# A change to a kernel

A Trainium2 kernel in raw Bass. Each change is traced through the code before it is run; then its result is given, and at the end why.

## The inputs

From the reference program:

~~~python
D_MODEL = 1024
BATCH = 1
SEQ = 1024
DEPTH = 1
D_MIX = D_MODEL
HEAD_DIM = 64
D_HYENA = D_MIX // 2
D_FOURIER = D_MIX - D_HYENA
N_HYENA_HEADS = D_HYENA // HEAD_DIM
N_FOURIER_GROUPS = D_FOURIER // HEAD_DIM
N_MIX_HEADS = N_HYENA_HEADS + N_FOURIER_GROUPS
D_IN_PROJ = 3 * D_HYENA + D_FOURIER
SHORT_CONV = 3
FILTER_EMB = 33
FILTER_BANDS = (FILTER_EMB - 1) // 2
FILTER_ORDER = 64
N_INNER_MLPS = 2
DECAY_FAST_PCT = 0.3
DECAY_SLOW_PCT = 1.5
DECAY_TARGET = 1e-2
N_GROUPS = 4
EXPERTS_PER_GROUP = 8
N_EXPERTS = N_GROUPS * EXPERTS_PER_GROUP
TOP_K = 2
D_EXPERT = D_MODEL // 2
MOE_BLOCK = 128
EPS = 1e-6
CHUNK = 64
BAND_CHUNKS = 9
ATTN_HEADS = 8
ATTN_WIDTH = ATTN_HEADS * HEAD_DIM
POOL_WINDOWS = (2, 4, 8, 16)
POOL_GROUPS = len(POOL_WINDOWS)
POOL_WIDTH = D_MODEL // 2
POOL_GROUP_DIM = POOL_WIDTH // POOL_GROUPS
MAX_REL_DIST = 256
N_REL = 2 * MAX_REL_DIST + 1
D_FF = 2816
CONV_WIDTH = 3
N_BRANCH = 2
_drawn_inputs = setup_inputs
def setup_inputs(seed=0):
    out = dict(first_inputs(seed))
    for name, value in second_inputs(seed + 1).items():
        if name != "x":
            out[name + "_2"] = value
    return out
def setup_inputs(seed=0):
    import zlib
    import numpy as np
    out = dict(_drawn_inputs(seed))
    spreads = {}
    factors = {'f_b_in': 3.695,
     'f_freq': 3.945,
     'b_group': 5.377,
     'b_router': 4.203,
     'b_gate_2': 8.0,
     'rel_bias_2': 6.346,
     'conv_b_2': 6.838}
    for name, (base, spread) in spreads.items():
        noise = np.random.default_rng([zlib.crc32(name.encode()), seed]).standard_normal(out[name].shape)
        drawn = base * np.exp(spread * noise) if base else spread * noise
        out[name] = jnp.asarray(drawn.astype(out[name].dtype))
    for name, factor in factors.items():
        out[name] = (out[name] * factor).astype(out[name].dtype)
    return out
~~~

## The kernel

This version passes the check below. Parts that the changes do not touch are left out, as marked.

~~~python
from contextlib import ExitStack, contextmanager
import numpy as np
import concourse.bass as bass
from concourse import mybir
ALU = mybir.AluOpType
ACT = mybir.ActivationFunctionType
AX_X = mybir.AxisListType.X
F32 = mybir.dt.float32
I32 = mybir.dt.int32
F32R = mybir.dt.float32r
P = 128
SEQ = 1024
D = 1024
TT = SEQ // P
KT = D // P
BANK = 512
EPS = 1e-6
D_HYENA = 512
# ... lines 19 to 24 stand in the diff
HALF = SEQ // 2
JT = HALF // P
TWO_PI = 2.0 * np.pi
QUART = HALF // 2
# ... lines 29 to 61 left out
KEYS = BAND + CHUNK
KEY_TILES = KEYS // P
REL = 256
EXT = P + KEYS - 1
WINDOWS = (2, 4, 8, 16)
D_FF = 2816
FT = D_FF // P
# ... lines 69 to 82 left out
def col(params, name, i, rows=P):
    at, n = COLS[name]
# ... lines 85 to 88 left out
        self.sem = sem
# ... lines 90 to 103 left out
class SplitRing:
# ... lines 105 to 116 left out
    def load(self, engine, s, use, source, first=False):
# ... lines 118 to 120 left out
    def high(self, act, s, use, first=False):
# ... lines 122 to 124 left out
        self.nc.scalar.activation(self.high_part[:, s], self.place(s, use), ACT.Copy).then_inc(self.high_done[s], 1)
# ... lines 126 to 133 left out
class WideProduct:
    def __init__(self, nc, m, mem, name, xT, weight, raw, raw_in, ps):
        def sb(part, shape):
            return mem.enter_context(nc.sbuf_tensor(f"{name}_{part}", shape, F32R))
        self.nc, self.xT, self.weight, self.raw, self.ps = nc, xT, weight, raw, ps
# ... lines 139 to 149 left out
    def weight_high(self, act, k):
        act.wait_ge(self.raw_in[k], 16)
        self.nc.scalar.activation(self.w[0][:, k, :], self.raw[k], ACT.Copy).then_inc(self.w_high, 1)
# ... lines 153 to 181 left out
def quarter_rows(A, n, a):
    rows = A["half_tables"][n, a * 2 * P:(a + 1) * 2 * P, 0:QUART]
# ... lines 184 to 212 left out
def project_first(nc, m, A, hT, filt):
    with ExitStack() as mem:
        sem = m.sem
# ... lines 216 to 222 left out
        ps = mem.enter_context(nc.psum_tensor("proj_ps", [P, PAIRS, 2, BANK], F32))
# ... lines 224 to 232 left out
        squares = filt.lag_sum[:, 0:2, :].rearrange("p h c -> p (h c)")
        sums, rms, rstd = (mem.enter_context(nc.sbuf_tensor(f"norm1_{part}", [P, TT], F32)) for part in ("sums", "rms", "rstd"))
# ... lines 235 to 238 left out
        rstd_done = sem("norm1_rstd_done")
# ... lines 240 to 248 left out
        def _(sp):
# ... lines 250 to 271 left out
            for par in range(2):
                for phase in range(2):
                    at = 4 * par + 2 * phase
                    rows = A["decay"][par * HALF:(par + 1) * HALF, :].rearrange("(a p s) c -> p s a c", p=P, s=2)
                    sp.dma_start(filt.decay[:, at:at + 2, :], rows[:, phase, :, :]).then_inc(filt.decay_in, 16)
# ... lines 277 to 283 left out
        def _(pe):
# ... lines 285 to 312 left out
            def taps(n):
# ... lines 314 to 318 left out
                rows = slice(n % 2 * F_ORDER, (n % 2 + 1) * F_ORDER)
# ... lines 320 to 351 left out
        def _(act):
            def leave(t):
                act.wait_ge(full_done, t + 1)
                nc.scalar.activation(hT[0][:, :, t * P:(t + 1) * P], full[:, t % 2, :, :], ACT.Copy).then_inc(high_done, 1)
            act.wait_ge(m.eps_set, 1)
            for t in range(TT):
# ... lines 358 to 360 left out
                nc.scalar.activation(squares, x[:, t, :], ACT.Square, accum_out=sums[:, t:t + 1]).then_inc(summed, 1)
# ... lines 362 to 392 left out
        def _(pool):
# ... lines 394 to 399 left out
            for t in range(TT):
                pool.wait_ge(high_done, t + 1)
                here = slice(t * P, (t + 1) * P)
# ... lines 403 to 411 left out
        def _(dve):
# ... lines 413 to 450 left out
            nc.vector.memset(m.eps[:], EPS).then_inc(m.eps_set, 1)
            dve.wait_ge(params_in, 16)
            for t in range(TT):
                dve.wait_ge(rms_done, t + 1)
                nc.vector.reciprocal(rstd[:, t:t + 1], rms[:, t:t + 1]).then_inc(rstd_done, 1)
                dve.wait_ge(rstd_done, t + 1)
                if t >= 2:
                    dve.wait_ge(turned, t - 1)
                nc.vector.tensor_scalar(scaled[:, t % 2, :], x[:, t, :], rstd[:, t:t + 1], None, ALU.mult).then_inc(scaled_done, 1)
# ... lines 460 to 465 left out
            for c in range(COUNT):
# ... lines 467 to 470 left out
                if c >= 3 * HT:
# ... lines 472 to 475 left out
                    if c == SIZE_AFTER + 1:
                        dve.wait_ge(filt.size_mm, 1)
                        at, n = COLS["f_bias"]
                        nc.vector.reciprocal(m.inv_size[:], filter_ps[:, 0, 0:HT])
# ... lines 480 to 499 left out
def transform_mixes(nc, m, A, filt):
    with ExitStack() as mem:
        def sb(name, shape, dt=F32):
            return mem.enter_context(nc.sbuf_tensor(name, shape, dt))
        sem = m.sem
        SLOTS = 4
        pair = sb("pair", [P, 2 * P])
        znat = sb("znat", [P, 2 * JT, D_HYENA])
        U = sb("U", [P, 2, 2, JT, BANK])
        folded = sb("folded", [P, 2, HT, 2, QUART])
# ... lines 510 to 516 stand in the diff
        even_part = flat[:, 0:4 * SEQ].rearrange("p (g f c) -> p g f c", g=2, c=BANK)
        odd_part = folded[:].rearrange("p a h q n -> p a (h q n)").rearrange("p g (f c) -> p g f c", c=BANK)
        V = flat.rearrange("p (g r f c) -> p g r f c", g=2, r=4, c=BANK)
# ... lines 520 to 526 stand in the diff
        lag_sum, lag_dif, spec_table = filt.lag_sum, filt.lag_dif, filt.table
        lag_neg = chan[:, 0, :, :, :].rearrange("p a h n -> p a (h n)").rearrange("p a (b n) -> p a b n", b=2)
        spec_even = chan[:, 1, :, :, :].rearrange("p a h n -> p a (h n)").rearrange("p a (b n) -> p (a b) n", b=2)
        spec_later = znat[:, 0:2, :]
# ... lines 531 to 547 left out
        mid_kept = sem("mid_kept")
# ... lines 549 to 554 stand in the diff
        mixed = sem("mix_mixed")
# ... lines 556 to 558 left out
        rstd_done = sem("head_rstd_done")
        rstd_high_done = sem("head_rstd_high_done")
        rstd_split = sem("head_rstd_split")
        spread_mm = sem("head_spread_mm")
        normed = sem("head_normed0")
# ... lines 564 to 567 left out
        SQUARED = tuple(range(HT, KT)) + tuple(range(HT))
        block = mem.enter_context(nc.Block())
        def table_tile(n):
# ... lines 571 to 577 left out
            return A["back_tables"][par, trig, f * P:(f + 1) * P, h * QUART:(h + 1) * QUART]
        def place(n):
            here = table[:, n % SLOTS, :]
            if n >= BACK:
                return here[:, 0:QUART]
            return here.rearrange("p (s f) -> p s f", s=2) if n < DFT else here
# ... lines 584 to 588 left out
        def _(sp):
            for n in range(N_TILES):
                if n >= SLOTS:
                    sp.wait_ge(tab_used, n - SLOTS + 1)
                sp.dma_start(place(n), table_tile(n)).then_inc(tab_in[n % SLOTS], 16)
# ... lines 594 to 603 stand in the diff
        @block.tensor
        def _(pe):
# ... lines 606 to 700 left out
            for f in range(2):
                pe.wait_ge(v_done, f + 1)
                for h in range(2):
                    for par in range(2):
                        for trig in range(2):
                            n = BACK + f * 8 + h * 4 + par * 2 + trig
                            arrived(n)
                            for phase in range(2):
                                at = (2 * phase + par) * P
                                for c in range(HT):
                                    last = nc.tensor.matmul(ps[:, HT * h + c, at:at + P],
                                                            V[:, trig, par + 2 * phase, f, c * P:(c + 1) * P],
                                                            table[:, n % SLOTS, phase:QUART:2],
                                                            start=(f == 0 and par == 0 and trig == 0 and phase == 0),
                                                            stop=(f == 1 and par == 1 and trig == 1 and phase == 1))
                            last.then_inc(tab_used, 1)
# ... lines 717 to 739 stand in the diff
        def _(act):
            def keep_chan(n):
                act.wait_ge(chan_mm, n + 1)
                par, a = n // 2, n % 2
                nc.scalar.activation(chan[:, par, a, :, :].rearrange("p (b c) n -> p b (c n)", b=2),
                                     ps[:, 2 * a:2 * a + 2, :], ACT.Copy).then_inc(chan_kept, 1)
            for n in range(2 * JT):
                act.wait_ge(z_turned, n + 1)
                nc.scalar.activation(znat[:, n, :], ps[:, n % 4, :], ACT.Copy).then_inc(z_kept, 1)
            for g in range(4):
# ... lines 750 to 753 left out
                nc.scalar.activation(later[:, g % 2], ps[:, at:at + 2, :], ACT.Copy).then_inc(later_kept, 1)
            act.wait_ge(filt.lags_done, 2 * JT)
            for trig, data in enumerate((lag_sum, lag_dif)):
                nc.scalar.activation(lag_neg[:, trig, :, :], data[:, 2 * JT - 2:2 * JT, :], ACT.Copy, scale=-1.0) \
                    .then_inc(neg_done, 1)
            for trig in range(2):
# ... lines 760 to 762 left out
                nc.scalar.activation(spec_later, ps[:, 2:4, :], ACT.Copy).then_inc(spec_later_kept, 1)
# ... lines 764 to 769 left out
            for i in range(2):
                nc.scalar.activation(mids[:, i, :], ps[:, 4, 0:HT], ACT.Copy, scale=float((1 - 2 * i) / np.sqrt(SEQ * HEAD))).then_inc(mid_kept, 1)
            act.wait_ge(mid_kept, 2)
            act.wait_ge(tab_used, DFT + 4)
            for c in range(HT):
                for i in range(2):
                    nc.scalar.activation(four_low[:, c, i:HALF:2], ps[:, 4 + c, i:HALF:2], ACT.Identity,
                                         bias=mids[:, i, c:c + 1]).then_inc(four_kept, 1)
            act.wait_ge(tab_used, DFT + 8)
            nc.scalar.activation(four_high, ps[:, 0:4, :], ACT.Copy).then_inc(four_kept, 1)
            def square(h, c):
# ... lines 781 to 812 stand in the diff
            for trig, op in enumerate((ALU.add, ALU.subtract)):
                last = nc.gpsimd.tensor_tensor(folded[:, trig, :, 0, 1:QUART], given[:, :, 2:HALF:2],
# ... lines 815 to 821 left out
        def _(dve):
# ... lines 823 to 825 left out
            for g in range(4):
                par, trig = g // 2, g % 2
                dve.wait_ge(later_kept, g + 1)
                here, other = ps[:, 4 * (g % 2):4 * (g % 2) + 2, :], later[:, g % 2]
                into = odd_part if par else even_part
                nc.vector.tensor_tensor(into[:, trig, 0:2, :], here, other, ALU.add)
                if par:
                    nc.vector.tensor_tensor(into[:, 1 - trig, 2:4, :], here, other, ALU.subtract).then_inc(split_done, 1)
                else:
                    first, second = (other, here) if trig else (here, other)
# ... lines 836 to 883 left out
            for h in range(2):
                dve.wait_ge(tab_used, BACK + 8 + 4 * (h + 1))
                for c in range(HT):
                    x0 = by_residue(c, h)
# ... lines 888 to 907 stand in the diff
            return mem.enter_context(nc.sbuf_tensor(name, shape, dt))
        sem = m.sem
        router = m.router
        sb("head_area", [P, 4 * SEQ])
        spread_r, rstd, rstd_high, rstd_rest = m.head_spread_r, m.head_rstd, m.head_rstd_high, m.head_rstd_rest
        LATER = (slice(QUART, BANK), slice(BANK, SEQ))
        w_high = sb("w_out_high", [P, KT, D], F32R)
        w_rest = sb("w_out_rest", [P, KT, D], F32R)
        x_high = sb("mix_high", [P, 2, KT, P], F32R)
        x_rest = sb("mix_rest", [P, 2, KT, P], F32R)
        sums = sb("norm2_sums", [P, TT])
# ... lines 919 to 923 left out
        squares = raw[:, 4, :]
        g_row = raw[:, 5, :]
        ps_w = mem.enter_context(nc.psum_tensor("w_out_ps", [P, 2, 2, BANK], F32))
        ps_t = mem.enter_context(nc.psum_tensor("norm2_ps", [P, 2, BANK], F32))
        ps_l = mem.enter_context(nc.psum_tensor("logit_ps", [P, BANK], F32))
        ps_m = mem.enter_context(nc.psum_tensor("head_mean_ps", [P, BANK], F32))
# ... lines 930 to 933 left out
        spread_banks = (ps_t[:, 0, :], ps_t[:, 1, :], ps_m[:], ps_l[:])
        g_in = sem("norm2_gamma_in")
        rstd_done = sem("head_rstd_done2")
        rstd_high_done = sem("head_rstd_high_done2")
        rstd_split = sem("head_rstd_split2")
        spread_mm = sem("head_spread_mm2")
        normed = sem("head_normed")
# ... lines 941 to 987 left out
                                    g_col[:].unsqueeze(2).to_broadcast([P, KT, NL]), ALU.mult).then_inc(router_scaled, 1)
        @block.tensor
        def _(pe):
            def across(i, first):
                here = LATER[i]
                if i:
                    pe.wait_ge(rstd_split, 1)
                for c in range(first, first + 4):
# ... lines 996 to 1005 stand in the diff
                    pe.wait_ge(added, t - 1)
                for k in range(KT):
                    if t == 0:
                        pe.wait_ge(w_rest_done, k + 1)
                    elif t == 1:
                        if k == 1:
                            across(0, 4)
                        if k == 3:
                            across(1, 0)
                        if k == 5:
                            across(1, 4)
                    elif k == KT // 2:
                        if t == 2:
                            logits_across(0)
                        turn(t - 1)
                    for half in range(2):
                        cols = slice(half * BANK, (half + 1) * BANK)
# ... lines 1023 to 1025 left out
            def turn(t):
                pe.wait_ge(added, t + 1)
                if t:
                    pe.wait_ge(hT_done, t)
                else:
                    pe.wait_ge(normed, 2 * KT)
                for k in range(KT):
                    last = nc.tensor.transpose(ps_t[:, k // 4, k % 4 * P:(k % 4 + 1) * P], m.res[:, t, k:D:KT], m.ident[:])
                last.then_inc(turned, 1)
            def logits_across(t):
                pe.wait_ge(hT_done, t + 1)
                if t == 0:
                    pe.wait_ge(normed, 2 * KT)
                    pe.wait_ge(router_scaled, 1)
                else:
                    pe.wait_ge(logitT_kept, t)
                H = P // 2
# ... lines 1043 to 1046 left out
            def logits(t):
                pe.wait_ge(logitT_kept, t + 1)
                if t == 0:
                    pe.wait_ge(pick_done, 1)
                    pe.wait_ge(normed, 2 * KT)
                else:
                    pe.wait_ge(logit_out, t)
                nc.tensor.matmul(ps_l[:, t * NL:(t + 1) * NL], logitT[:], router_pick[:], start=True, stop=True) \
                    .then_inc(router.logit_mm, 1)
            tile_product(0)
            across(0, 0)
# ... lines 1058 to 1068 left out
        def _(act):
            def weight_high(k):
                act.wait_ge(m.w_out_in[k], 16)
                nc.scalar.activation(w_high[:, k, :], raw[:, k, :], ACT.Copy).then_inc(w_high_done, 1)
            def tile_high(t):
                if t >= 2:
                    act.wait_ge(normed, KT if t < TT // 2 else 2 * KT)
                    act.wait_ge(tile_done, t - 1)
                nc.scalar.activation(x_high[:, t % 2, :, :], m.mixT[:, :, t * P:(t + 1) * P], ACT.Copy).then_inc(x_high_done, 1)
            def norm(t):
                act.wait_ge(added, t + 1)
# ... lines 1080 to 1083 left out
                nc.scalar.activation(squares, m.res[:, t, :], ACT.Square, accum_out=sums[:, t:t + 1]).then_inc(tile_squared, 1)
                act.wait_ge(tile_squared, t + 1)
                nc.scalar.activation(rms[:, t:t + 1], sums[:, t:t + 1], ACT.Sqrt, bias=m.eps[:], scale=1.0 / D) \
                    .then_inc(tile_rms, 1)
            def keep(t):
# ... lines 1089 to 1091 left out
                nc.scalar.activation(hT[:, t % 2, :, :].rearrange("p (b k) c -> p b (k c)", b=2), ps_t[:], ACT.Copy) \
                    .then_inc(hT_done, 1)
            def keep_logits(t):
# ... lines 1095 to 1097 left out
                nc.scalar.activation(logitT[:], ps_m[:, 0:P], ACT.Copy).then_inc(logitT_kept, 1)
            weight_high(0)
            tile_high(0)
            for k in range(1, KT):
# ... lines 1102 to 1108 stand in the diff
                norm(t)
# ... lines 1110 to 1115 left out
        def _(dve):
            def weight_rest(k):
                dve.wait_ge(w_high_done, k + 1)
                nc.vector.tensor_tensor(w_rest[:, k, :], raw[:, k, :], w_high[:, k, :].bitcast(F32), ALU.subtract) \
                    .then_inc(w_rest_done, 1)
            def head_normed(i):
                here = LATER[i]
                for c in range(KT):
                    dve.wait_ge(spread_mm, i * KT + c + 1)
                    nc.vector.scalar_tensor_tensor(out=m.mixT[:, c, here], in0=m.mixT[:, c, here],
                                                   scalar=col(m.params, "mix_g", c),
                                                   in1=spread_banks[c % 4][:, 0:here.stop - here.start],
                                                   op0=ALU.mult, op1=ALU.mult).then_inc(normed, 1)
            def tile_rest(t):
                dve.wait_ge(x_high_done, t + 1)
                nc.vector.tensor_tensor(x_rest[:, t % 2, :, :], m.mixT[:, :, t * P:(t + 1) * P],
# ... lines 1132 to 1137 left out
            def reciprocal_root(t):
                dve.wait_ge(tile_rms, t + 1)
                nc.vector.reciprocal(norm_rstd[:, t:t + 1], rms[:, t:t + 1]).then_inc(tile_rstd, 1)
# ... lines 1141 to 1153 left out
            weight_rest(0)
# ... lines 1155 to 1164 stand in the diff
            dve.wait_ge(m.x_in, 16 * TT)
            dve.wait_ge(g_in, 16)
            def take_logits(t):
                dve.wait_ge(router.logit_mm, t + 1)
# ... lines 1169 to 1176 left out
            for t in range(TT):
                if t == 2:
                    dve.wait_ge(router.loaded, 112)
                    for slot in range(2):
                        nc.vector.tensor_scalar(router.place[:, slot, :], router.tokens[:], -float(NOWHERE), None, ALU.add)
# ... lines 1182 to 1192 left out
def first_mixer(nc, m, A):
    m.w_out_in = [m.sem(f"w_out_in{k}") for k in range(KT)]
    at = nc.sbuf_base + -nc.sbuf_base % 32 + ExpertWeights.FIRST[0] * UNIT * 4
    m.early_raw = nc.alloc_sbuf_tensor_at("expert_early_raw", [P, len(ExpertWeights.FIRST), UNIT], F32, offset=at)
# ... lines 1197 to 1206 stand in the diff
                    filt = Filter(nc, m, mem)
# ... lines 1208 to 1210 left out
class Router:
    def __init__(self, nc, m, mem):
        def sb(name, shape, dt=F32):
            return mem.enter_context(nc.sbuf_tensor(name, shape, dt))
        self.b = sb("router_b", [P, NL])
        self.before = sb("before", [P, P])
# ... lines 1217 to 1221 left out
        self.tokens = sb("token_ids", [P, TT])
# ... lines 1223 to 1227 left out
    def load(self, sp, A):
# ... lines 1229 to 1235 left out
        sp.dma_start(self.tokens[:], A["token_ids"]).then_inc(self.loaded, 16)
# ... lines 1237 to 1289 left out
class Rows:
    SLOTS = 3
    def __init__(self, nc, m, mem):
        self.nc, self.m = nc, m
        self.data = mem.enter_context(nc.sbuf_tensor("rows", [CAP, self.SLOTS, D], F32))
# ... lines 1295 to 1299 left out
def route(nc, m, A, router, weights, rows):
    with ExitStack() as mem:
        def sb(name, shape, dt=F32):
            return mem.enter_context(nc.sbuf_tensor(name, shape, dt))
        sem = m.sem
        before, idx, limits, ps = router.before, router.idx, router.limits, router.ps
# ... lines 1306 to 1319 left out
        both = sb("both", [P, TT, EXPERTS])
        paired = sb("paired", [P, EXPERTS, TT + 1])
        going_on = sb("going_on", [P, EXPERTS, TT + 1])
        earlier = sb("earlier", [P, EXPERTS, TT + 1])
# ... lines 1324 to 1339 left out
        placed_w = nc.alloc_sbuf_tensor_at("placed_weights", [P, 2, TT, listed_blocks], F32,
                                           offset=nc.sbuf_base + -nc.sbuf_base % 32)
# ... lines 1342 to 1363 left out
        def _(sp):
# ... lines 1365 to 1369 left out
            sp.wait_ge(rows.landed[0], 16)
# ... lines 1371 to 1393 left out
        def _(pool):
# ... lines 1395 to 1397 left out
            nc.gpsimd.memset(rows.data[:], 0.0).then_inc(rows.blank, 1)
            pool.wait_ge(rows.blank, 1)
# ... lines 1400 to 1517 left out
def experts(nc, m, A, weights, taken):
    with ExitStack() as mem:
        def sb(name, shape, dt=F32):
            return mem.enter_context(nc.sbuf_tensor(name, shape, dt))
        sem = m.sem
# ... lines 1523 to 1525 left out
        rows, rows_in = taken.data, taken.landed
# ... lines 1527 to 1582 left out
        def x_high_part(act):
            nc.scalar.activation(x_high[:], ps_x[:, :, 0:CAP], ACT.Copy).then_inc(x_high_done, 1)
# ... lines 1585 to 1587 left out
        def hid_high_part(act):
            nc.scalar.activation(hid_high[:], ps_hid[:, :, 0:CAP], ACT.Copy).then_inc(hid_high_done, 1)
# ... lines 1590 to 1592 left out
        def left(act, s, w):
            nc.scalar.activation(y[:, s, 0:BANK], ps_y[0:CAP, 0, :], ACT.Copy, scale=w).then_inc(y_left, 1)
# ... lines 1595 to 1862 left out
def mixture(nc, m, A):
    with ExitStack() as mem:
        with ExitStack() as places:
            weights = ExpertWeights(nc, m, places, A)
            weights.add_parts(nc, places)
            rows = Rows(nc, m, places)
# ... lines 1869 to 1874 left out
    at = QKVU_COLS[kind] + c * P
    return A["w_in_2"][0].rearrange("(k p) n -> p k n", p=P)[:, :, at:at + P]
def project_second(nc, m, A, hT):
    with ExitStack() as mem:
        sem = m.sem
# ... lines 1880 to 1887 left out
        squares, gamma_row = m.attT[:, 0, :], m.gamma_row[:]
        final_row, final_in = m.final_row[:], m.final_in
        stats = mem.enter_context(nc.sbuf_tensor("norm3_stats", [P, 7, TT], F32))
        totals, rms, rstd = ([stats[:, 2 * i + n, :] for n in range(2)] for i in range(3))
        squared = [sem(f"{name}_squared") for name in ("final", "norm3")]
        rms_done = [sem(f"{name}_rms_done") for name in ("final", "norm3")]
        rstd_done = [sem(f"{name}_rstd_done") for name in ("final", "norm3")]
        normed = sem("final_normed")
# ... lines 1896 to 1905 left out
        sums = place[:, 5 * D:5 * D + 2 * LONG].rearrange("p (n c) -> p n c", n=2)
        m.bias = place[:, 2 * D:2 * D + HEADS * KEYS].rearrange("p (h k) -> p h k", h=HEADS)
# ... lines 1908 to 1911 left out
        ps = mem.enter_context(nc.psum_tensor("qkvu_ps", [P, 4, 2, BANK], F32))
# ... lines 1913 to 1922 left out
        tiles = [job for job in jobs if job[0] != "g"]
# ... lines 1924 to 1928 left out
        def bank(j, half):
# ... lines 1930 to 1938 left out
        def _(sp):
            for t in range(2, TT):
                m.combined_rows.load(sp, t)
            for t in range(TT):
                sp.wait_ge(normed, t + 1)
# ... lines 1944 to 1960 left out
            for h in range(HEADS):
                rows = bass.AP(tensor=m.bias_rows.tensor, offset=h * P * EXT + P - 1, ap=[[EXT - 1, P], [1, KEYS]])
                sp.dma_start(m.bias[:, h, :], rows).then_inc(bias_in, 16)
        @block.tensor
        def _(pe):
# ... lines 1966 to 2014 left out
            for kk in range(KT // 2):
                n = len(tiles) + kk
                ring.arrived(pe, n % S, n // S)
                for t in range(TT):
                    here = slice(t * P, (t + 1) * P)
# ... lines 2020 to 2165 left out
def band_attention(nc, m, A):
    with ExitStack() as mem:
        def sb(name, shape, dt=F32):
            return mem.enter_context(nc.sbuf_tensor(name, shape, dt))
        sem = m.sem
# ... lines 2171 to 2210 left out
        def _(pe):
            def scores(n):
# ... lines 2213 to 2217 left out
                for at in range(0, width, BANK):
                    n_keys = min(BANK, width - at)
                    for h in range(2):
                        rows = slice(HEAD * h, HEAD * (h + 1))
# ... lines 2222 to 2259 left out
        def _(act):
            def exponent(n, h):
                width = key_tiles(ITEMS[n][0]) * P
                act.wait_ge(ntop_done, 2 * n + h + 1)
                nc.scalar.activation(score[:, n % R, h, 0:width], score[:, n % R, h, 0:width], ACT.Exp,
                                     bias=ntop[:, n, h:h + 1], accum_out=total[:, n, h:h + 1]).then_inc(exp_done, 1)
# ... lines 2266 to 2319 left out
        def sb(name, shape, dt=F32):
            return mem.enter_context(nc.sbuf_tensor(name, shape, dt))
        sem = m.sem
# ... lines 2323 to 2466 left out
        def sb(part, shape):
            return mem.enter_context(nc.sbuf_tensor(f"{name}_{part}", shape, F32))
        self.res = res
        self.squares = sb("squares", [P, D])
        self.sums = sb("sums", [P, TT])
        self.rms = sb("rms", [P, TT])
        self.rstd = sb("rstd", [P, TT])
# ... lines 2474 to 2479 left out
        self.rstd_done = m.sem(f"{name}_rstd_done")
# ... lines 2481 to 2490 left out
    def vector_part(self, nc, dve, m, t, ps, res_in=None):
# ... lines 2492 to 2507 left out
def mix_output(nc, m, A, raw, blocks, up):
    with ExitStack() as mem:
        sem = m.sem
        norm = PostNorm(nc, m, mem, "mix_post", m.res)
        ps = mem.enter_context(nc.psum_tensor("w_o_ps", [P, 2, 2, BANK], F32))
        ps_t = mem.enter_context(nc.psum_tensor("norm4_ps", [P, 2, KT, P], F32))
        wide = WideProduct(nc, m, mem, "w_o", m.mixT, A["w_o_2"][0], raw, m.w_o_in, ps)
        sums, rms, rstd = (mem.enter_context(nc.sbuf_tensor(f"norm4_{part}", [P, TT], F32)) for part in ("sums", "rms", "rstd"))
# ... lines 2516 to 2518 left out
        rstd_done = sem("norm4_rstd_done")
# ... lines 2520 to 2577 left out
        def _(dve):
            H = KT // 2
            at, _ = COLS["norm_ffn_pre_2"]
            gamma = m.params[:, at:at + KT].unsqueeze(2).to_broadcast([P, KT, P])
            def normed(t):
# ... lines 2583 to 2621 left out
class TokenBlocks:
    ORDER = B11, B21, T2, T1, T3, T4, B22 = range(7)
    def __init__(self, nc, m, mem):
        self.nc, self.m = nc, m
        H = KT // 2
# ... lines 2627 to 2634 left out
    def place(self, given, plain, mixed):
        H = KT // 2
        if given in (self.T1, self.T2, self.T3):
            return mixed[:, (self.T1, self.T2, self.T3).index(given)]
        k, tokens = {self.B11: (0, 0), self.B21: (H, 0), self.T4: (0, BANK), self.B22: (H, BANK)}[given]
# ... lines 2640 to 2663 left out
def ffn_up(nc, m, A, blocks, up, pieces):
    with ExitStack() as mem:
        def sb(name, shape, dt=F32):
            return mem.enter_context(nc.sbuf_tensor(name, shape, dt))
        sem = m.sem
        H = KT // 2
        SLOTS = 10
# ... lines 2671 to 2674 left out
        sums = flat[:, 4 * D:6 * D].rearrange("p (n k c) -> p n k c", n=4, k=H)
# ... lines 2676 to 2684 left out
        ps = mem.enter_context(nc.psum_tensor("up_ps", [P, 8, BANK], F32))
# ... lines 2686 to 2875 left out
class DownPieces:
    SLOTS = 3
# ... lines 2878 to 2889 left out
        sem = m.sem
# ... lines 2891 to 2899 left out
        ps = mem.enter_context(nc.psum_tensor("down_ps", [P, QUAD, 2, BANK], F32))
# ... lines 2901 to 3016 left out
def second_block(nc, m, A, section):
    m.res_dram = nc.dram_tensor("residual", (SEQ, D), F32).ap()
    m.prod_dram = nc.dram_tensor("gated_products", (FT, P, SEQ), F32).ap()
    m.bias_rows = nc.dram_tensor("bias_rows", (HEADS, P, EXT), F32).ap()
    with ExitStack() as mem:
        mem.enter_context(nc.sbuf_tensor("mixT2_room", [P, KT, SEQ], F32))
        m.mixT = m.mixT2
        with ExitStack() as mem2:
            def sb(name, shape, dt=F32):
                return mem2.enter_context(nc.sbuf_tensor(name, shape, dt))
# ... lines 3027 to 3033 left out
            with nc.sbuf_tensor("v", [P, TT, ATT], F32) as m.v:
                m.ring_high_at = nc.sbuf_base + -nc.sbuf_base % 32
                with nc.sbuf_tensor("qkvu_w_room", [P, 4, KT, P], F32):
# ... lines 3037 to 3077 left out
        def sb(name, shape, dt=F32):
            return ctx.enter_context(nc.sbuf_tensor(name, shape, dt))
        self.sem = nc.alloc_semaphore
# ... lines 3081 to 3085 left out
        self.eps = sb("eps", [P, 1])
# ... lines 3087 to 3102 left out
        def sem(name):
            made.append(nc.alloc_semaphore(name))
            return made[-1]
        self.sem = sem
        yield
        self.sem = whole
# ... lines 3109 to 3137 left out
    before = np.triu(np.ones((P, P)), 1)
# ... lines 3139 to 3173 left out
    arrays, A = {}, {}
    for name, a in _laid_out(inputs).items():
        arrays[f"in_{name}_dram"] = a
        A[name] = nc.dram_tensor(f"in_{name}_dram", a.shape, mybir.dt.from_np(a.dtype), kind="ExternalInput").ap()
# ... lines 3178 to 3181 left out
~~~

## The check

Each version is built for the chip and then run in the instruction-level simulator with its race detector on. The run must end, and the outputs must be finite and agree with the reference within bounds. A version can fail by a data race, a semaphore race, a deadlock, NaN or inf, wrong values, a read of memory that it has not written, or a refusal by the build. The simulator fills memory that was never written with NaN and refuses most reads of bytes that still belong to an earlier tile.

## Change 1, to the kernel above

~~~diff
--- before.py
+++ after.py
@@ -19,6 +19,7 @@
 HT = D_HYENA // P
 HEAD = 64
 NH = D // HEAD
+STRIP = 32
 F_EMB = 33
 F_BANDS = (F_EMB - 1) // 2
 F_ORDER = 64
@@ -510,7 +511,7 @@
         chan = sb("chan", [P, 2, 2, HT, 2 * P])
         table = sb("mix_table", [P, SLOTS, HALF])
         mids = sb("mids", [P, 2, HT])
-        pick = sb("head_pick", [P, KT, NH])
+        pick = sb("head_pick", [P, KT + 1, NH])
         root_table = sb("root_table", [P, 1])
         ps = mem.enter_context(nc.psum_tensor("mix_ps", [P, 8, BANK], F32))
         flat = m.res[:].rearrange("p t d -> p (t d)")
@@ -520,7 +521,7 @@
         w_out_raw = m.K[:].rearrange("p a b f c -> p (a b f c)").rearrange("p (n c) -> p n c", c=SEQ)
         later = chan[:, 1, :, :, :].rearrange("p a h n -> p a (h n)").rearrange("p a (b n) -> p a b n", b=2)
         squares = [U[:, h].rearrange("p a f c -> p (a f) c") for h in range(2)]
-        head_rows = znat[0:NH, 0:2, :].rearrange("p a n -> p (a n)").rearrange("p (k n) -> p k n", n=P)
+        head_rows = znat[:, 0:2, :].rearrange("p a n -> p (a n)").rearrange("p (k n) -> p k n", n=P)
         spread_r, rstd, rstd_high, rstd_rest = m.head_spread_r, m.head_rstd, m.head_rstd_high, m.head_rstd_rest
         four_low = folded[:, 0, :, :, :].rearrange("p h q n -> p h (q n)")
         four_high = folded[:, 1, :, :, :].rearrange("p h q n -> p h (q n)")
@@ -549,6 +550,7 @@
         v_done = sem("v_done")
         four_kept = sem("four_kept")
         pick_in = sem("head_pick_in")
+        pick_blank = sem("head_pick_blank")
         head_rows_in = sem("head_spread_in")
         spread_done = sem("head_spread_done")
         given_done = sem("mix_given_done")
@@ -594,10 +596,11 @@
                 if n >= BACK + 12:
                     if n == BACK + 12:
                         sp.wait_ge(v_done, 2)
-                        sp.dma_start(head_rows, A["head_spread"]).then_inc(head_rows_in, 16)
+                        for g in range(4):
+                            sp.dma_start(head_rows[g * STRIP:g * STRIP + NH], A["head_spread"]).then_inc(head_rows_in, 16)
                     load_w_out(sp, n - (BACK + 12))
                 if n == 1:
-                    sp.dma_start(pick[:], A["head_pick"]).then_inc(pick_in, 16)
+                    sp.dma_start(pick[:, 0:KT, :], A["head_pick"]).then_inc(pick_in, 16)
                     sp.dma_start(pair[:], A["pair_table"].rearrange("p t c -> p (t c)")).then_inc(pair_in, 16)
             for k in range(N_TILES - (BACK + 12), KT):
                 load_w_out(sp, k)
@@ -717,23 +720,27 @@
             def mean(h, ns):
                 for n in ns:
                     pe.wait_ge(squared[h], n + 1)
-                    last = nc.tensor.matmul(ps[0:NH, h, :], pick[:, SQUARED[n], :], squares[h][:, SQUARED[n], :],
-                                            start=(n == 0), stop=(n == KT - 1))
+                    c = SQUARED[n]
+                    for g in range(2 * h, 2 * h + 2):
+                        tokens = slice(g % 2 * QUART, (g % 2 + 1) * QUART)
+                        last = nc.tensor.matmul(ps[g * STRIP:(g + 1) * STRIP, h, 0:QUART], pick[:, c:c + 2, :],
+                                                squares[h][:, c, tokens], start=(n == 0), stop=(n == KT - 1))
                     if n == KT - 1:
                         last.then_inc(mean_mm[h], 1)
             pe.wait_ge(pick_in, 16)
+            pe.wait_ge(pick_blank, 1)
             pe.wait_ge(mixed, HT)
             mean(0, range(KT))
+            mean(1, range(HT))
             pe.wait_ge(mixed, 2 * HT)
-            mean(1, range(HT))
             pe.wait_ge(spread_done, 1)
             pe.wait_ge(rstd_split, 1)
             for c in range(KT):
                 if c >= 6:
                     pe.wait_ge(normed, c - 5)
                 bank = ps[:, 2 + c % 6, 0:QUART]
-                nc.tensor.matmul(bank, spread_r[:, c, :], rstd_high[:, 0:QUART], start=True, stop=False)
-                nc.tensor.matmul(bank, spread_r[:, c, :], rstd_rest[:, 0:QUART], start=False, stop=True) \
+                nc.tensor.matmul(bank, spread_r[0:NH, c, :], rstd_high[0:NH, :], start=True, stop=False)
+                nc.tensor.matmul(bank, spread_r[0:NH, c, :], rstd_rest[0:NH, :], start=False, stop=True) \
                     .then_inc(spread_mm, 1)
             mean(1, range(HT, KT))
         @block.scalar
@@ -781,32 +788,33 @@
                 here = slice(h * BANK, (h + 1) * BANK)
                 nc.scalar.activation(squares[h][:, c, :], m.mixT[:, c, here], ACT.Square).then_inc(squared[h], 1)
             def head_rms(h):
+                here = slice(2 * h * STRIP, 2 * (h + 1) * STRIP)
                 act.wait_ge(mean_mm[h], 1)
-                nc.scalar.activation(rstd[:, h * BANK:(h + 1) * BANK], ps[0:NH, h, :], ACT.Sqrt, bias=m.eps[0:NH, :]) \
+                nc.scalar.activation(rstd[here, :], ps[here, h, 0:QUART], ACT.Sqrt, bias=m.eps[here, :]) \
                     .then_inc(rms_done, 1)
-            def head_rstd_high(i):
-                here = slice(i * QUART, (i + 1) * QUART)
-                act.wait_ge(rstd_done, i + 1)
-                nc.scalar.activation(rstd_high[:, here], rstd[:, here], ACT.Copy).then_inc(rstd_high_done, 1)
+            def head_rstd_high():
+                here = slice(0, 2 * STRIP)
+                act.wait_ge(rstd_done, 1)
+                nc.scalar.activation(rstd_high[here, :], rstd[here, :], ACT.Copy).then_inc(rstd_high_done, 1)
             nc.scalar.activation(root_table[:], m.eps[:], ACT.Sqrt)
             act.wait_ge(v_done, 2)
             for h in range(2):
                 act.wait_ge(given_done, h + 1)
                 for c in range(HT, KT):
                     square(h, c)
-            act.wait_ge(head_rows_in, 16)
+            act.wait_ge(head_rows_in, 4 * 16)
             nc.scalar.activation(spread_r[:], head_rows, ACT.Copy).then_inc(spread_done, 1)
             for h in range(2):
                 for c in range(HT):
                     act.wait_ge(mixed, h * HT + c + 1)
                     square(h, c)
             head_rms(0)
-            head_rstd_high(0)
-            head_rstd_high(1)
+            head_rstd_high()
             head_rms(1)
         @block.gpsimd
         def _(pool):
             given = m.mixT[:, HT:2 * HT, :]
+            nc.gpsimd.memset(pick[:, KT:KT + 1, :], 0.0).then_inc(pick_blank, 1)
             pool.wait_ge(U_done, 1)
             nc.gpsimd.tensor_copy(folded[:, 0, :, 0, 0:1], given[:, :, 0:1])
             nc.gpsimd.memset(folded[:, 1, :, 0, 0:1], 0.0)
@@ -888,20 +896,17 @@
                     nc.vector.scalar_tensor_tensor(
                         out=x0, in0=ps[:, HT * h + c, :].rearrange("p (r i) -> p r i", r=4),
                         scalar=m.inv_size[:, c:c + 1], in1=x0, op0=ALU.mult, op1=ALU.mult).then_inc(mixed, 1)
-            def head_rstd(i):
-                here = slice(i * QUART, (i + 1) * QUART)
-                nc.vector.reciprocal(rstd[:, here], rstd[:, here]).then_inc(rstd_done, 1)
-                dve.wait_ge(rstd_high_done, i + 1)
-                nc.vector.tensor_tensor(rstd_rest[:, here], rstd[:, here], rstd_high[:, here].bitcast(F32),
-                                        ALU.subtract).then_inc(rstd_split, 1)
+            here = slice(0, 2 * STRIP)
             dve.wait_ge(rms_done, 1)
-            head_rstd(0)
+            nc.vector.reciprocal(rstd[here, :], rstd[here, :]).then_inc(rstd_done, 1)
+            dve.wait_ge(rstd_high_done, 1)
+            nc.vector.tensor_tensor(rstd_rest[here, :], rstd[here, :], rstd_high[here, :].bitcast(F32),
+                                    ALU.subtract).then_inc(rstd_split, 1)
             for c in range(KT):
                 dve.wait_ge(spread_mm, c + 1)
                 nc.vector.scalar_tensor_tensor(out=m.mixT[:, c, 0:QUART], in0=m.mixT[:, c, 0:QUART],
                                                scalar=col(m.params, "mix_g", c), in1=ps[:, 2 + c % 6, 0:QUART],
                                                op0=ALU.mult, op1=ALU.mult).then_inc(normed, 1)
-            head_rstd(1)
 def head_norm_route(nc, m, A):
     with ExitStack() as mem:
         def sb(name, shape, dt=F32):
@@ -996,10 +1001,13 @@
                     n = i * KT + c
                     if n >= 4:
                         pe.wait_ge(normed, n - 3)
-                    bank = spread_banks[c % 4][:, 0:here.stop - here.start]
-                    nc.tensor.matmul(bank, spread_r[:, c, :], rstd_high[:, here], start=True, stop=False)
-                    nc.tensor.matmul(bank, spread_r[:, c, :], rstd_rest[:, here], start=False, stop=True) \
-                        .then_inc(spread_mm, 1)
+                    for g in range(here.start // QUART, here.stop // QUART):
+                        rows = slice(g * STRIP, g * STRIP + NH)
+                        at = g * QUART - here.start
+                        bank = spread_banks[c % 4][:, at:at + QUART]
+                        nc.tensor.matmul(bank, spread_r[rows, c, :], rstd_high[rows, :], start=True, stop=False)
+                        last = nc.tensor.matmul(bank, spread_r[rows, c, :], rstd_rest[rows, :], start=False, stop=True)
+                    last.then_inc(spread_mm, 1)
             def tile_product(t, between=None):
                 pe.wait_ge(x_rest_done, t + 1)
                 if t >= 2:
@@ -1102,7 +1110,7 @@
                 weight_high(k)
             tile_high(1)
             act.wait_ge(rstd_done, 1)
-            nc.scalar.activation(rstd_high[:, BANK:SEQ], rstd[:, BANK:SEQ], ACT.Copy).then_inc(rstd_high_done, 1)
+            nc.scalar.activation(rstd_high[2 * STRIP:P, :], rstd[2 * STRIP:P, :], ACT.Copy).then_inc(rstd_high_done, 1)
             for t in range(TT):
                 if t + 2 < TT:
                     tile_high(t + 2)
@@ -1155,10 +1163,10 @@
             tile_rest(0)
             for k in range(1, KT):
                 weight_rest(k)
-            nc.vector.reciprocal(rstd[:, BANK:SEQ], rstd[:, BANK:SEQ]).then_inc(rstd_done, 1)
+            nc.vector.reciprocal(rstd[2 * STRIP:P, :], rstd[2 * STRIP:P, :]).then_inc(rstd_done, 1)
             tile_rest(1)
             dve.wait_ge(rstd_high_done, 1)
-            nc.vector.tensor_tensor(rstd_rest[:, BANK:SEQ], rstd[:, BANK:SEQ], rstd_high[:, BANK:SEQ].bitcast(F32),
+            nc.vector.tensor_tensor(rstd_rest[2 * STRIP:P, :], rstd[2 * STRIP:P, :], rstd_high[2 * STRIP:P, :].bitcast(F32),
                                     ALU.subtract).then_inc(rstd_split, 1)
             head_normed(0)
             head_normed(1)
@@ -1197,10 +1205,10 @@
     with nc.sbuf_tensor("K", [P, 2, 2, JT, BANK], F32) as m.K:
         with nc.sbuf_tensor("mixT", [P, KT, SEQ], F32) as m.mixT:
             at = nc.sbuf_base + -nc.sbuf_base % 32
-            m.head_spread_r = nc.alloc_sbuf_tensor_at("head_spread_r", [NH, KT, P], F32R, offset=at)
-            m.head_rstd = nc.alloc_sbuf_tensor_at("head_rstd", [NH, SEQ], F32, offset=at + SEQ * 4)
-            m.head_rstd_high = nc.alloc_sbuf_tensor_at("head_rstd_high", [NH, SEQ], F32R, offset=at + 2 * SEQ * 4)
-            m.head_rstd_rest = nc.alloc_sbuf_tensor_at("head_rstd_rest", [NH, SEQ], F32R, offset=at + 3 * SEQ * 4)
+            m.head_spread_r = nc.alloc_sbuf_tensor_at("head_spread_r", [P, KT, P], F32R, offset=at)
+            m.head_rstd = nc.alloc_sbuf_tensor_at("head_rstd", [P, QUART], F32, offset=at + SEQ * 4)
+            m.head_rstd_high = nc.alloc_sbuf_tensor_at("head_rstd_high", [P, QUART], F32R, offset=at + 2 * SEQ * 4)
+            m.head_rstd_rest = nc.alloc_sbuf_tensor_at("head_rstd_rest", [P, QUART], F32R, offset=at + 3 * SEQ * 4)
             with nc.sbuf_tensor("zT", [P, HT, SEQ], F32) as m.zT:
                 with nc.sbuf_tensor("hT1_high", [P, KT, SEQ], F32R) as high, \
                         nc.sbuf_tensor("hT1_rest", [P, KT, SEQ], F32R) as rest, ExitStack() as mem:
~~~

### Trace

1. The diff, hunk by hunk.
- `STRIP = 32` is new.
- `pick` grows from [P, 8, 16] to [P, 9, 16], which is 64 bytes more per partition.
- `head_rows` now views all 128 partitions of `znat[:, 0:2, :]`.
- New semaphore `pick_blank`.
- Four DMAs replace one on `head_rows_in`, and the `pick` DMA targets slots 0 to 7.
- `mean` writes 32-partition strips: bank 0 for g = 0, 1 and bank 1 for g = 2, 3, columns 0:256. `mean(1, range(HT))` moves ahead of the second `mixed` wait. The spread products read rows 0:16.
- ACT root, copy and counts change, and Pool gains a memset of `pick[:, 8:9, :]`.
- DVE does one reciprocal and one subtract on rows 0:64, and `head_rstd(1)` is gone.
- `across` loops over g, reading rows 32g to 32g+16.
- The later ACT and DVE steps work on rows 64:128.
- The four fixed-address tensors become 128 partitions high, and the three rstd tensors are 256 columns wide.

2. Pick. Does every lhsT column have a value? For n = 0, SQUARED[0] = 4, so `pick[:, 4:6, :]` gives 2×16 = 32 columns. For n = 3, c = 7 and `pick[:, 7:9, :]` needs slot 8. `nc.gpsimd.memset(pick[:, KT:KT + 1, :], 0.0).then_inc(pick_blank, 1)` writes it, and `pe.wait_ge(pick_blank, 1)` stands before the first mean. The DMA writes only slots 0:8, so the two writers are disjoint. The memset is Pool's first instruction and waits on nothing.

3. Mean outputs. g = 0 writes ps[0:32, 0, 0:256] from tokens 0:256. g = 1 writes ps[32:64, 0] from 256:512. For h = 1, g = 2 writes ps[64:96, 1] and g = 3 writes ps[96:128, 1]. Start partitions 0/32/64/96 are the legal column tiles. Does the start of g = 1 wipe g = 0's partial sum? The Trainium skill's PSUM page says the zero region is the bank times the written quadrants, and quadrants 0 and 1 differ, so both sums survive. Column tiles may share a bank on different partitions. All these products have K = 128, so they are not different row tiles.

4. Moved `mean(1, range(HT))`. Is bank 1 free? The inverse results for h = 0 are in banks 0 to 3. DVE increments `mixed` once per c, so `pe.wait_ge(mixed, HT)` shows those four banks read. The remaining DVE reads are of banks 4 to 7. The squares for c = 4..7 come from `square(h, c)`, counted by `squared[1]` 1 to 4, and ACT produces them without needing the moved PE work. No cycle forms. Bank 1's sums stay open while spread uses banks 2 to 7, and `mean(1, range(HT, KT))` continues with n = 4..7 and start false.

5. Garbage rows. Rows 16:32 of each strip get the sums of tile c under slot c+1. They are written, because M = 32. ACT reads ps[0:64, 0, 0:256] after `mean_mm[0]` and adds eps of 1e-6 in the root. Head-pick values are in an unshown part. If they are averaging weights, these rows are nonnegative and the reciprocal is finite. `m.eps` is [P, 1], so `m.eps[64:128]` exists.

6. `head_rows`. The DMAs fill rows 0:16, 32:48, 64:80 and 96:112, and the ACT copy reads all 128. What is in 16:32? `spec_later = znat[:, 0:2, :]` was fully written by `activation(spec_later, ps[:, 2:4, :])`, in the same tensor. ACT has waited `v_done` 2 since then, which follows DVE's use of those products. The bytes are therefore written and finite. The wait of `4 * 16` = 64 is the whole total of the four DMAs, so no partial count can pass it. The first spread, `spread_r[0:NH, c, :]`, reads loaded rows.

7. Counts after the removals. DVE: rms_done 1, reciprocal, rstd_done 1, ACT copy, rstd_high_done 1, subtract, rstd_split 1. PE waits `rstd_split` 1. `head_rms(1)` raises rms_done to 2 with no waiter. Nobody waits for a second rstd_done in this block. The subtract's two SBUF inputs both start at partition 0.

8. Fixed places. spread_r takes 8·128·4 = 4096 bytes per partition at `at`, and the rstd tensors take 1024 bytes each at +4096, +8192 and +12288. Each stays inside the byte range per partition it had before. New partitions 16..127 of that range overlap zT's bytes. zT is 16 KiB, and its readers (the turns counted by `z_turned`) work on all partitions well before `v_done` 2. Closed as far as the lines are printed.

9. `across(0, …)`. here = 256:512, so g runs over 1 only. rows = 32:48 and at = 0, with the bank at columns 0:256. rstd_high and rstd_rest rows 32:48 were filled in the earlier block as part of 0:64. `normed` n−3 for n = 4 is 1, which covers bank 0 of c = 0. One row tile writes each bank.

10. `across(1, …)`. here = 512:1024, so g runs over 2 and 3. For c = 0:
- g = 2: rows 64:80, at = 0, `spread_banks[0][:, 0:256]`, high then rest.
- g = 3: rows 96:112, at = 256, `spread_banks[0][:, 256:512]`, high then rest.

Columns are disjoint, and in queue order g = 2's sum comes before g = 3's start clears bits, so the arithmetic holds if the two do not overlap. Can the two run together? K = 16 at partition 64 puts the first pair in row tile 64, while partition 96 puts the second in row tile 96. The skill's TensorE page says matmuls in distinct row groups run concurrently, starting about 4 ns apart. Both have M = 128 and write all four quadrants of one 2 KiB bank. The skill's PSUM page says different row tiles may not access one bank at the same time: two such TensorE writes of one tiling mode into one bank × quadrant raise the collision, and software must synchronize them.

11. Is anything between them? The loop has only `last = nc.tensor.matmul(...)` after the g = 2 pair, and `last.then_inc(spread_mm, 1)` comes after g = 3. The only waits, `normed` n−3 and `rstd_split`, stand before the g loop. Queue order makes starts and completions monotone but leaves the two streams overlapping. For c = 3 and c = 7 the bank is ps_l, with the same result. Before the change one K = 16 product at row 0 wrote all 512 columns, so this hazard is new.

12. Do other added products share it? In the transform block the spread products all use row tile 0. The K = 128 products nearby occupy every row group. Only `across(1, …)` pairs row tiles in one bank.

13. Later engine work. ACT copies rows 64:128 after `rstd_done` 1 of this block, and DVE subtracts after `rstd_high_done`. Both inputs start at 64. `head_rms(1)` wrote rstd rows 64:128 before the block ended. This closes.

14. Weighing. Values, counts and lifetimes hold. The one fault is the g = 2 and g = 3 pair in one bank with no wait, in every c of `across(1, …)`. The forecast is a PSUM bank conflict reported at the first such pair. The doubt is whether the simulator follows row tiles inside the one TensorE queue; if it does not, the version would pass.

Verdict before the run: it fails with a data race (chance of passing: 36 in 100).

### Result

The version failed with a data race.

~~~text
PsumBankConflict: PSUM bank conflict (core 0): PE WRITE(norm2_ps) and the earlier PE WRITE(norm2_ps) both use PSUM bank 4, partitions 0-31, and nothing orders them: the earlier instruction is PE instruction #1302 and engine PE is only synchronized with PE instructions through #1282. PSUM collision: two Tensor Engine matmuls from different row tiles (stationary operands at SBUF partitions 64 and 96, tiling mode 32x128) write the same PSUM bank quadrant (partitions 0-127 and 0-127) without ordering. The PE array runs different row tiles of one tiling mode concurrently; on trn2 this is NRT error 1004 (PSUM_COLLISION) at 4 or more fp32 columns per matmul and silently wrong sums at 1-2 columns.
Prior Instruction I-2483 :  PE Matmult out=[dt.float32@norm2_ps_set:[[1024, 128], [1, 256]]] in=[dt.float32r@head_rstd_rest_54_set+16384:[[256, 16], [1, 256]], dt.float32r@head_spread_r_51_set+65536:[[1024, 16], [1, 128]]] start_tensor_calc=False stop_tensor_calc=True tile_size=(32, 128) tile_position=(64, 0) 
Current Instruction I-2484 :  PE Matmult out=[dt.float32@norm2_ps_set+256:[[1024, 128], [1, 256]]] in=[dt.float32r@head_rstd_high_53_set+24576:[[256, 16], [1, 256]], dt.float32r@head_spread_r_51_set+98304:[[1024, 16], [1, 128]]] start_tensor_calc=True stop_tensor_calc=False tile_size=(32, 128) tile_position=(96, 0) 
~~~

## Trying a fix

Steps 10 and 11 name this fault: `head_rstd_rest` at partition 64 and `head_rstd_high` at 96 are g = 2 and g = 3 of `across(1, ...)`, both in `norm2_ps`, bank 4. The repair must order g = 3 after completion of g = 2, for every `c`.

~~~diff
--- before.py
+++ after.py
@@ -943,4 +943,5 @@
         rstd_split = sem("head_rstd_split2")
         spread_mm = sem("head_spread_mm2")
+        strip_mm = sem("head_strip_mm")
         normed = sem("head_normed")
         w_high_done = sem("w_out_high_done")
@@ -1003,4 +1004,6 @@
                         pe.wait_ge(normed, n - 3)
                     for g in range(here.start // QUART, here.stop // QUART):
+                        if g == 3:
+                            pe.wait_ge(strip_mm, c + 1)
                         rows = slice(g * STRIP, g * STRIP + NH)
                         at = g * QUART - here.start
@@ -1008,4 +1011,6 @@
                         nc.tensor.matmul(bank, spread_r[rows, c, :], rstd_high[rows, :], start=True, stop=False)
                         last = nc.tensor.matmul(bank, spread_r[rows, c, :], rstd_rest[rows, :], start=False, stop=True)
+                        if g == 2:
+                            last.then_inc(strip_mm, 1)
                     last.then_inc(spread_mm, 1)
             def tile_product(t, between=None):
~~~

The increment sits on the last g = 2 matmul, so the wait for `c + 1` orders g = 3 after it in all eight rounds. Each round raises `strip_mm` once before its wait, so nothing deadlocks. Reuse of a bank by the next `c` is already ordered through `normed`, and `spread_mm` still rises once per `c`. The risks left are one more semaphore and a value or bank fault after the first stop; both look small. Chance of passing: 88 in 100.

The patched version passed the check.

The pass confirms that the wait on `strip_mm` orders the g = 2 and g = 3 products and that no second fault lay behind them, in simulation, since the patched version was not run on a chip. It cures the fault and gives up the overlap of the two row tiles. The forecast's "by the next `c`" is inexact: `spread_banks[c % 4]` returns to a bank four values of `c` later. Its "must order" is too strict as well: giving the two products different banks would also remove the fault.

## Why change 1 failed

The rule stands on the Trainium skill's PSUM page: TensorE writes from different row tiles of one tiling mode into one bank × quadrant need an order that software supplies. Disjoint columns and queue order do not supply it. Before the change both products read rows from partition 0, hence one row tile.

The fault is real on a chip: the page records error 1004 at four or more fp32 columns per matmul, and 256 are written here.

The trace in hindsight. Step 10 decided it, and step 11 showed that no wait stands between the two pairs. Step 14's forecast of the first such pair matches c = 0 in the message. The result settles step 14's doubt: the checker does follow row tiles inside the TensorE queue.

Step 5 left the head-pick values open, step 6 inferred the `v_done` order against the use of `spec_later`, and step 8 took the readers of `zT` as finished; all three rested on left-out lines. The patched version leaves those parts as the change made them, so its pass supports all three, in simulation only.

To carry over. When matmuls of one tiling mode read their operands from different row tiles, as the strips of a split small-K product do, check that no two of them write the same PSUM bank × quadrant without a wait or an explicit drain that orders the second after the first has completed, even at disjoint columns.
